# A change to a kernel

A Trainium2 kernel in raw Bass. Each change is traced through the code before it is run; then its result is given, and at the end why.

## The inputs

From the reference program:

~~~python
D_MODEL = 1024
BATCH = 1
SEQ = 512
DEPTH = 2
N_A_LAYERS = DEPTH // 2
N_B_LAYERS = DEPTH - N_A_LAYERS
CONV_WIDTH = 2 * D_MODEL
CONV_KERNEL = 31
N_HEADS = 16
QK_NOPE_DIM = 128
QK_ROPE_DIM = 64
V_HEAD_DIM = 128
KV_LORA_RANK = D_MODEL // 4
Q_LORA_RANK = D_MODEL // 2
ROPE_THETA = 10000.0
Q_BLOCK = 128
LN_EPS = 1e-5
RMS_EPS = 1e-6
MASK_VALUE = -1e30
kernel_name = "yoco_conformer_conv_mla_deepnorm"
_drawn_inputs = setup_inputs
def setup_inputs(seed: int = 0) -> dict:
    key = jax.random.key(seed)
    ks = jax.random.split(key, 20)
    f32 = jnp.float32
    beta = (8.0 * DEPTH) ** -0.25
    E = CONV_WIDTH
    HV = N_HEADS * V_HEAD_DIM
    def dense(k, shape, fan_in, scale=1.0):
        return jax.random.normal(k, shape, f32) * (scale * fan_in ** -0.5)
    def gain(k, shape):
        return 1.0 + 0.02 * jax.random.normal(k, shape, f32)
    def small(k, shape):
        return 0.02 * jax.random.normal(k, shape, f32)
    return {
        "x": jax.random.normal(ks[0], (BATCH, SEQ, D_MODEL), f32),
        "positions": jnp.broadcast_to(jnp.arange(SEQ, dtype=jnp.int32), (BATCH, SEQ)),
        "ln_g": gain(ks[1], (DEPTH, D_MODEL)),
        "ln_b": small(ks[2], (DEPTH, D_MODEL)),
        "a_w_in": dense(ks[3], (N_A_LAYERS, D_MODEL, 3 * E), D_MODEL),
        "a_b_in": small(ks[4], (N_A_LAYERS, 3 * E)),
        "a_conv_w": dense(ks[5], (N_A_LAYERS, CONV_KERNEL, E), CONV_KERNEL),
        "a_conv_b": small(ks[6], (N_A_LAYERS, E)),
        "a_norm_g": gain(ks[7], (N_A_LAYERS, E)),
        "a_norm_b": small(ks[8], (N_A_LAYERS, E)),
        "a_w_out": dense(ks[9], (N_A_LAYERS, E, D_MODEL), E, beta),
        "a_b_out": small(ks[10], (N_A_LAYERS, D_MODEL)),
        "kv_w_down": dense(ks[11], (D_MODEL, KV_LORA_RANK + QK_ROPE_DIM), D_MODEL),
        "kv_norm_g": gain(ks[12], (KV_LORA_RANK,)),
        "kv_w_uk": dense(ks[13], (KV_LORA_RANK, N_HEADS, QK_NOPE_DIM), KV_LORA_RANK),
        "kv_w_uv": dense(ks[14], (KV_LORA_RANK, N_HEADS, V_HEAD_DIM), KV_LORA_RANK),
        "b_w_in": dense(ks[15], (N_B_LAYERS, D_MODEL, Q_LORA_RANK + HV), D_MODEL),
        "b_q_norm_g": gain(ks[16], (N_B_LAYERS, Q_LORA_RANK)),
        "b_w_uq": dense(ks[17], (N_B_LAYERS, Q_LORA_RANK, N_HEADS, QK_NOPE_DIM + QK_ROPE_DIM), Q_LORA_RANK),
        "b_w_out": dense(ks[18], (N_B_LAYERS, HV, D_MODEL), HV, beta),
    }
def setup_inputs(seed=0):
    import zlib
    import numpy as np
    out = dict(_drawn_inputs(seed))
    spreads = {}
    factors = {'a_b_in': 8.0,
     'a_conv_b': 8.0,
     'a_norm_g': 8.0,
     'a_norm_b': 8.0,
     'a_b_out': 4.085,
     'kv_norm_g': 8.0,
     'b_q_norm_g': 8.0}
    for name, (base, spread) in spreads.items():
        noise = np.random.default_rng([zlib.crc32(name.encode()), seed]).standard_normal(out[name].shape)
        drawn = base * np.exp(spread * noise) if base else spread * noise
        out[name] = __import__('jax').numpy.asarray(drawn.astype(out[name].dtype))
    for name, factor in factors.items():
        out[name] = (out[name] * factor).astype(out[name].dtype)
    return out
~~~

## The kernel

This version passes the check below. Parts that the changes do not touch are left out, as marked.

~~~python
from contextlib import ExitStack
import numpy as np
import concourse.bass as bass
from concourse import mybir
F32 = mybir.dt.float32
F32R = mybir.dt.float32r
I32 = mybir.dt.int32
ALU = mybir.AluOpType
ACT = mybir.ActivationFunctionType
P = 128
BANK = 512
DEPTH = 2
D_MODEL = 1024
SEQ = 512
CONV_WIDTH = 2 * D_MODEL
TAPS = 31
PAD = TAPS - 1
N_HEADS = 16
NOPE = 128
ROPE = 64
V_DIM = 128
KV_RANK = D_MODEL // 4
Q_RANK = D_MODEL // 2
ALPHA = (2.0 * DEPTH) ** 0.25
LN_EPS = 1e-5
RMS_EPS = 1e-6
MASK_VALUE = -1e30
MAX_START = -3e38
SM_SCALE = float((NOPE + ROPE) ** -0.5)
ROPE_THETA = 10000.0
KD = D_MODEL // P
CT = CONV_WIDTH // P
RT = SEQ // P
KQ = Q_RANK // P
KV = KV_RANK // P
PAIRS = N_HEADS // 2
HALVES = D_MODEL // BANK
ROUND = 4
ROUNDS = CT // ROUND
CHUNK = KD * P
# ... lines 41 to 43 left out
LATENTS = KV + 1 + KQ
ROPE_CHUNK = LAT0 + KV
BZ0 = LAT0 + LATENTS
FIN0 = BZ0 + N_HEADS
RAW_SLOTS = 2
SLOTS = 4
RESIDENT = SLOTS
UV = 0
QR = UV + KV * 2 * V_DIM
UK = QR + KQ * 2 * ROPE
QN = UK + KV * 2 * NOPE
BUNDLE = QN + KQ * 2 * NOPE
BUNDLE_PARTS = ((UV, UK), (UK, BUNDLE))
V_BIN = 0
V_CONVB = V_BIN + 3 * CT
V_NG = V_CONVB + CT
V_NB = V_NG + CT
V_KVG = V_NB + CT
V_QG = V_KVG + KV
V_ALL = V_QG + KQ
TWO_PI = 2.0 * np.pi
PI_A = 6.28125
PI_B = float(np.float32(np.floor((TWO_PI - PI_A) * 2.0 ** 20) / 2.0 ** 20))
PI_C = float(np.float32(TWO_PI - PI_A - PI_B))
ROUNDER = 1.5 * 2.0 ** 23
PI_SAFE = 3.1415925
def wait(eng, semaphore, value):
    if not isinstance(value, int) or value > 0:
        eng.wait_ge(semaphore, value)
def trunk_kernel(nc, x, positions, ln_g, ln_b, a_w_in, a_b_in, a_conv_w, a_conv_b, a_norm_g,
# ... lines 74 to 85 left out
    with ExitStack() as ctx:
        def sem(name):
            return ctx.enter_context(nc.semaphore(name))
        place = [-(-nc.sbuf_base // 32) * 32]
        def region(words):
            at = place[0]
            place[0] = at + -(-words * 4 // 32) * 32
            assert place[0] <= nc.sbuf_usable_end
            return at
        def at(name, base, offset_words, shape, dtype=F32):
            return nc.alloc_sbuf_tensor_at(name, shape, dtype, offset=base + 4 * offset_words)
        def own(name, shape, dtype=F32):
            words = 1
            for n in shape[1:]:
                words *= n
            return at(name, region(words), 0, shape, dtype)
        TILE = SEQ
# ... lines 103 to 109 left out
        ident = own("ident", [P, P])
# ... lines 111 to 123 left out
        top = own("top", [P, RT])
        neg_top = own("neg_top", [P, RT])
        denom = own("denom", [P, RT])
        waited = own("waited", [P, RT])
        inv_denom = own("inv_denom", [P, RT])
# ... lines 129 to 182 left out
        k_hi = [at(f"k_hi{i}", reg_acc, (0 + i) * TILE, [P, SEQ], F32R) for i in range(2)]
        k_lo = [at(f"k_lo{i}", reg_acc, (2 + i) * TILE, [P, SEQ], F32R) for i in range(2)]
        q_hi = [at(f"q_hi{i}", reg_acc, (4 + i) * TILE, [P, SEQ], F32R) for i in range(2)]
        q_lo = [at(f"q_lo{i}", reg_acc, (6 + i) * TILE, [P, SEQ], F32R) for i in range(2)]
        v_hi = [at(f"v_hi{i}", reg_acc, (8 + 2 * i) * TILE, [P, RT, 2 * V_DIM], F32R) for i in range(2)]
        v_lo = [at(f"v_lo{i}", reg_acc, (12 + 2 * i) * TILE, [P, RT, 2 * V_DIM], F32R) for i in range(2)]
        qr_hi = [at(f"qr_hi{i}", reg_e, i * TILE, [P, SEQ], F32R) for i in range(2)]
        qr_lo = [at(f"qr_lo{i}", reg_e, (2 + i) * TILE, [P, SEQ], F32R) for i in range(2)]
        bundle_raw = at("bundle_raw", reg_xt, 8 * TILE, [P, BUNDLE])
        bundle_hi = [at(f"bundle_hi{i}", reg_w, i * BUNDLE, [P, BUNDLE], F32R) for i in range(2)]
        bundle_lo = [at(f"bundle_lo{i}", reg_w, (2 + i) * BUNDLE, [P, BUNDLE], F32R) for i in range(2)]
        prob_at = [0, 1, 3, 6]
        prob = at("prob", reg_xt, 8 * TILE + BUNDLE, [P, 10 * P])
        pt_hi = at("pt_hi", reg_x, 0, [P, RT, SEQ], F32R)
        pt_lo = at("pt_lo", reg_x, 4 * TILE, [P, RT, SEQ], F32R)
        fg_hi = [at(f"fg_hi{i}", reg_u, i * TILE, [P, SEQ], F32R) for i in range(4)]
        fg_lo = [at(f"fg_lo{i}", reg_u, (4 + i) * TILE, [P, SEQ], F32R) for i in range(4)]
        bank = [ctx.enter_context(nc.psum_tensor(f"bank{i}", [P, BANK], F32)) for i in range(8)]
        x_landed = [sem(f"x_landed{r}") for r in range(RT)]
        small_landed = sem("small_landed")
        w_landed = [sem(f"w_landed{i}") for i in range(RAW_SLOTS)]
        w_hi_ready, w_lo_ready, w_used = sem("w_hi_ready"), sem("w_lo_ready"), sem("w_used")
        consts_ready = sem("consts_ready")
        vec_turned, taps_turned, vec_ready = sem("vec_turned"), sem("taps_turned"), sem("vec_ready")
        taps_hi_ready, taps_lo_ready, taps_ready = sem("taps_hi_ready"), sem("taps_lo_ready"), sem("taps_ready")
# ... lines 208 to 236 left out
        scores_done, masked, neg_top_ready, exp_done, inv_ready, prob_ready = (
            sem("scores_done"), sem("masked"), sem("neg_top_ready"), sem("exp_done"),
            sem("inv_ready"), sem("prob_ready"))
        prob_turned, pt_hi_ready, pt_lo_ready, pv_done, gate_ready = (
            sem("prob_turned"), sem("pt_hi_ready"), sem("pt_lo_ready"), sem("pv_done"), sem("gate_ready"))
        ln_rows_landed = sem("ln_rows_landed")
        stored = sem("stored")
        SMALL_DMAS = 9
        MEAN_AT, VAR_AT = 4, 9
        PROJ_BANK = (7, 5, 6, 7, 5, 5, 6)
        SQUARE_STEPS = (2 * KV - 1, 2 * KV - 1 + 2 * KQ - 1)
        def landed_value(c):
            extra = 16 if isinstance(c, int) and c >= ROPE_CHUNK and (c - ROPE_CHUNK) % RAW_SLOTS == 0 else 0
            return 16 * (c // RAW_SLOTS + 1) + extra
        def heads_loop(eng, step):
            with eng.Fori(0, ROUNDS - 1) as g:
                for s in range(1, ROUND + 1):
                    step(g, s)
            for s in range(1, ROUND):
                step(ROUNDS - 1, s)
        block = ctx.enter_context(nc.Block())
        @block.sync
        def _(sp):
# ... lines 260 to 272 left out
            def raw_free(c):
                wait(sp, w_hi_ready, c - RAW_SLOTS + 1)
                wait(sp, w_lo_ready, c - RAW_SLOTS + 1)
            def load_columns(c, slot, source, column, n=P):
                sp.dma_start(w_raw[slot][:].rearrange("p (k m) -> p k m", m=P),
                             source[:, :, bass.ds(column, P)]).then_inc(w_landed[slot], 16)
            def load_value_gate(j):
                for s in range(ROUND):
                    for w in range(2):
                        raw_free(2 * ROUND * j + 2 * s + w)
                        load_columns(None, w, w_in_a, w * CONV_WIDTH + (ROUND * j + s) * P)
# ... lines 284 to 290 left out
            def load_output_a(k):
                raw_free(OUT0 + k)
                sp.dma_start(w_raw[k % 2][:], w_out_a[k]).then_inc(w_landed[k % 2], 16)
# ... lines 294 to 331 left out
            def load_bundle(p):
                wait(sp, bundle_hi_ready, 2 * p)
                wait(sp, bundle_lo_ready, 2 * p)
                for off, source in ((UK, w_uk), (UV, w_uv)):
                    sp.dma_start(bundle_raw[:, off:off + KV * 2 * NOPE].rearrange("p (k m) -> p k m", k=KV),
# ... lines 337 to 344 left out
            def swap_rotary(p):
                sp.wait_ge(proj_hi_ready, 7 * p + 3)
                for b in range(4):
                    sp.dma_start(qr_swap[32 * b:32 * b + 32, :], qr_raw[32 * (b ^ 1):32 * (b ^ 1) + 32, :]
                                 ).then_inc(q_swapped, 16)
# ... lines 350 to 385 left out
            def split_lo(c, raw, slot):
                pool.wait_ge(w_hi_ready, c + 1)
                wait(pool, w_used, c - SLOTS + 1)
                nc.gpsimd.tensor_tensor(w_lo[slot][:], w_raw[raw][:], w_hi[slot][:].bitcast(F32),
                                        ALU.subtract).then_inc(w_lo_ready, 1)
            def glu(t, slot):
                pool.wait_ge(evacuated, 2 * t + 2)
                nc.gpsimd.tensor_tensor(u[:, bass.ds(t, 1), PAD:].rearrange("p o n -> p (o n)"), val[slot][:], sig[slot][:],
                                        ALU.mult).then_inc(u_ready, 1)
            def value_gate(j):
                for s in range(ROUND):
                    t = ROUND * j + s
                    for w in range(2):
                        split_lo(2 * t + w, w, (2 * s + w) % SLOTS)
                    if not isinstance(t, int) or t > 0:
                        glu(t - 1, (s - 1) % 2)
                    if not isinstance(j, int) or j > 0:
                        if s < 2:
                            conv_matrices(j, s)
                        if s == 2:
                            conv_input_lo(j)
            def conv_matrices(j, part):
                pool.wait_ge(w_used, 2 * ROUND * j - 1)
                lo, hi = (0, TAPS // 2) if part == 0 else (TAPS // 2, TAPS)
                n = hi - lo
                taps = conv_w_hi[:, bass.ds(j * (ROUND * TAPS) - TAPS + lo, n)].bitcast(F32)
                nc.gpsimd.tensor_tensor(diag_hi[:, lo:hi, :],
                                        ident[:].unsqueeze(1).broadcast_to([P, n, P]),
                                        taps.unsqueeze(2).broadcast_to([P, n, P]),
                                        ALU.mult).then_inc(diag_hi_ready, 1)
            def conv_input_lo(j):
                pool.wait_ge(cu_hi_ready, j)
                nc.gpsimd.tensor_tensor(cu_lo[:], u[:, bass.ds(ROUND * j - 1, 1), :].rearrange("p o n -> p (o n)"),
                                        cu_hi[:].bitcast(F32), ALU.subtract).then_inc(cu_lo_ready, 1)
# ... lines 420 to 432 left out
            def rstd_of_row(n):
                pool.wait_ge(var_row_ready, n + 1)
                nc.gpsimd.tensor_scalar(rstd_row[:, 0:1], mean_var[:, 1:2], LN_EPS, None, ALU.add
                                        ).then_inc(rstd_step, 1)
                pool.wait_ge(rstd_step, n + 1)
                nc.gpsimd.tensor_tensor(rstd_row[:, 1:2], rstd_row[:, 0:1], minus_half[:], ALU.pow
                                        ).then_inc(rstd_row_ready, 1)
            def add_ln_bias(n, r, rows):
                pool.wait_ge(row_scaled, n + 1)
                nc.gpsimd.tensor_tensor(res[:, r, :], res[:, r, :], rows[:, 1, :], ALU.add
                                        ).then_inc(row_ready, 1)
# ... lines 444 to 463 left out
            def split_bundle_lo(p, slot):
                for part, (lo, hi) in enumerate(BUNDLE_PARTS):
                    pool.wait_ge(bundle_hi_ready, 2 * p + part + 1)
                    nc.gpsimd.tensor_tensor(bundle_lo[slot][:, lo:hi], bundle_raw[:, lo:hi],
                                            bundle_hi[slot][:, lo:hi].bitcast(F32), ALU.subtract
                                            ).then_inc(bundle_lo_ready, 1)
            def rotate(p, slot):
                pool.wait_ge(q_swapped, 64 * (p + 1))
                nc.gpsimd.tensor_tensor(qr_raw[:], qr_raw[:], cos[:], ALU.mult).then_inc(rope_step, 1)
                nc.gpsimd.tensor_tensor(qr_swap[:], qr_swap[:], sin[:], ALU.mult).then_inc(rope_step, 1)
                pool.wait_ge(rope_step, 2 * p + 2)
                nc.gpsimd.tensor_tensor(qr_raw[:], qr_raw[:], qr_swap[:], ALU.add).then_inc(qr_rotated, 1)
                pool.wait_ge(qr_hi_ready, p + 1)
                nc.gpsimd.tensor_tensor(qr_lo[slot][:], qr_raw[:], qr_hi[slot][:].bitcast(F32), ALU.subtract
                                        ).then_inc(qr_lo_ready, 1)
# ... lines 479 to 496 left out
        def _(act):
# ... lines 498 to 509 left out
            def split_hi(c, raw, slot, landed):
                act.wait_ge(w_landed[raw], landed)
                wait(act, w_used, c - SLOTS + 1)
                nc.scalar.activation(w_hi[slot][:], w_raw[raw][:], ACT.Copy).then_inc(w_hi_ready, 1)
            def keep_value_gate(t, s):
                wait(act, u_ready, t - 1)
                act.wait_ge(w_used, 2 * t + 1)
                nc.scalar.activation(val[s % 2][:], bank[2 * s % 4][:], ACT.Identity,
                                     bias=vec[:, bass.ds(V_BIN + t, 1)]).then_inc(evacuated, 1)
                act.wait_ge(w_used, 2 * t + 2)
                nc.scalar.activation(sig[s % 2][:], bank[(2 * s + 1) % 4][:], ACT.Sigmoid,
                                     bias=vec[:, bass.ds(V_BIN + CT + t, 1)]).then_inc(evacuated, 1)
# ... lines 522 to 535 left out
            def conv_matrices(j, part):
                if part == 0:
                    act.wait_ge(w_used, 2 * ROUND * j - 1)
                for k in range(*((0, TAPS // 2) if part == 0 else (TAPS // 2, TAPS))):
                    nc.scalar.activation(
                        diag_lo[:, k, :], ident[:], ACT.Copy,
                        scale=conv_w_lo[:, bass.ds(j * (ROUND * TAPS) - TAPS + k, 1)].bitcast(F32)
                    ).then_inc(diag_lo_ready, 1)
            def conv_input_hi(j):
                act.wait_ge(u_ready, ROUND * j)
                nc.scalar.activation(cu_hi[:], u[:, bass.ds(ROUND * j - 1, 1), :].rearrange("p o n -> p (o n)"),
                                     ACT.Copy).then_inc(cu_hi_ready, 1)
            def keep_conv(j):
                act.wait_ge(pe_conv_done, j)
                nc.scalar.activation(acc[:, bass.ds(ROUND * j - 1, 1), :].rearrange("p o n -> p (o n)"), bank[6][:],
                                     ACT.Identity, bias=vec[:, bass.ds(V_CONVB + ROUND * j - 1, 1)]
                                     ).then_inc(pe_conv_kept, 1)
# ... lines 553 to 562 left out
            def keep_z(i):
                act.wait_ge(w_used, Z0 + i + 1)
                nc.scalar.activation(z_a[:, i, :], bank[i % 4][:], ACT.Silu,
                                     bias=vec[:, V_BIN + 2 * CT + i:V_BIN + 2 * CT + i + 1]
                                     ).then_inc(evacuated, 1)
            def z_split(i):
                c = Z0 + i
                split_hi(c, c % 2, c % SLOTS, landed_value(c))
            def square(t):
                act.wait_ge(centered, t + 1)
                wait(act, vsum_done, t - 1)
                nc.scalar.activation(sq[t % 2][:], acc[:, t, :], ACT.Square).then_inc(squared, 1)
            def branch_silu(t):
                act.wait_ge(scaled, t + 1)
                nc.scalar.activation(acc[:, t, :], acc[:, t, :], ACT.Silu,
                                     bias=vec[:, V_NB + t:V_NB + t + 1], scale=vec[:, V_NG + t:V_NG + t + 1]
                                     ).then_inc(silu_done, 1)
            def branch_hi(k):
                act.wait_ge(gated, k + 1)
                nc.scalar.activation(g_hi[:, k, :], acc[:, k, :], ACT.Copy).then_inc(g_hi_ready, 1)
            SILU_AT = VAR_AT + 2
            for i in range(CT):
# ... lines 585 to 631 left out
            def keep_latent(n):
                act.wait_ge(w_used, LAT0 + n + 1)
                nc.scalar.activation(lat[:, n, :], bank[n % 4][:], ACT.Copy).then_inc(evacuated, 1)
            def keep_gate(i):
                act.wait_ge(w_used, BZ0 + i + 1)
                nc.scalar.activation(gate[:, i, :], bank[(LATENTS + i) % 4][:], ACT.Silu).then_inc(evacuated, 1)
            def latent_hi(m, out_ap, in_ap):
                act.wait_ge(lat_scaled, m + 1)
                nc.scalar.activation(out_ap, in_ap, ACT.Copy).then_inc(lat_hi_ready, 1)
            for n in range(2, LATENTS + N_HEADS):
                c = LAT0 + n
# ... lines 643 to 661 left out
            def split_bundle_hi(p, slot):
                act.wait_ge(bundle_landed, 96 * (p + 1))
                wait(act, proj_done, 7 * (p - 1))
                for lo, hi in BUNDLE_PARTS:
                    nc.scalar.activation(bundle_hi[slot][:, lo:hi], bundle_raw[:, lo:hi], ACT.Copy
                                         ).then_inc(bundle_hi_ready, 1)
            def keep_pair(p, slot):
                for half in range(2):
                    act.wait_ge(proj_done, 7 * p + half + 1)
                    nc.scalar.activation(v_hi[slot][:, 2 * half:2 * half + 2, :],
                                         bank[PROJ_BANK[half]][:].rearrange("p (t n) -> p t n", t=2), ACT.Copy
                                         ).then_inc(proj_hi_ready, 1)
                act.wait_ge(proj_done, 7 * p + 3)
                wait(act, qr_lo_ready, p)
                nc.scalar.activation(qr_raw[:], bank[PROJ_BANK[2]][:], ACT.Copy).then_inc(proj_hi_ready, 1)
            def keep_head(p, e):
                for n, tile in ((0, k_hi), (1, q_hi)):
                    act.wait_ge(proj_done, 7 * p + 3 + 2 * e + n + 1)
                    nc.scalar.activation(tile[e][:], bank[PROJ_BANK[3 + 2 * e + n]][:], ACT.Copy
                                         ).then_inc(proj_hi_ready, 1)
            def rotary_hi(p, slot):
                act.wait_ge(qr_rotated, p + 1)
                nc.scalar.activation(qr_hi[slot][:], qr_raw[:], ACT.Copy).then_inc(qr_hi_ready, 1)
            def exps(h):
                act.wait_ge(neg_top_ready, h + 1)
                for b in range(RT):
                    n = (b + 1) * P
                    block_ = prob[:, prob_at[b] * P:prob_at[b] * P + n]
                    nc.scalar.activation(block_, block_, ACT.Exp, bias=neg_top[:, b:b + 1], scale=SM_SCALE,
                                         accum_out=denom[:, b:b + 1]).then_inc(exp_done, 1)
            def transposed_hi(h):
                for b in range(RT):
                    act.wait_ge(prob_turned, RT * h + b + 1)
                    nc.scalar.activation(pt_hi[:, 0:b + 1, b * P:(b + 1) * P],
                                         bank[2 + b % 2][:, 0:(b + 1) * P].rearrange("p (k n) -> p k n", k=b + 1),
                                         ACT.Copy).then_inc(pt_hi_ready, 1)
            act.wait_ge(w_used, FIN0)
            split_bundle_hi(0, 0)
            split_bundle_hi(1, 1)
            keep_pair(0, 0)
            keep_head(0, 0)
            rotary_hi(0, 0)
            keep_head(0, 1)
            exps(0)
            keep_pair(1, 1)
            transposed_hi(0)
            def head(g, s):
                h = ROUND * g + s
# ... lines 710 to 726 left out
            for k in range(CT):
                c = FIN0 + k
                split_hi(c, c % 2, c % SLOTS, landed_value(c))
                act.wait_ge(gate_ready, k + 1)
                wait(act, w_used, c - SLOTS + 1)
                nc.scalar.activation(fg_hi[k % 4][:], gate[:, k, :], ACT.Copy).then_inc(g_hi_ready, 1)
        @block.vector
        def _(dve):
# ... lines 735 to 737 left out
            def chained(instruction):
                instruction.then_inc(table_step, 1)
                steps[0] += 1
                dve.wait_ge(table_step, steps[0])
# ... lines 742 to 753 left out
            chained(nc.vector.tensor_scalar(angle[:], angle[:], PI_SAFE, -PI_SAFE, ALU.min, ALU.max))
            nc.vector.tensor_scalar(angle[:], angle[:], freq[:, 1:2], None, ALU.mult).then_inc(angles_ready, 1)
            for q in range(2 * RT):
                r, half = q // 2, q % 2
                dve.wait_ge(xt_hi_ready, q + 1)
                cut = (slice(None), slice(4 * half, 4 * half + 4), slice(r * P, (r + 1) * P))
                nc.vector.tensor_tensor(xt_lo[cut], bank[q % 4][:].rearrange("p (k n) -> p k n", k=4),
                                        xt_hi[cut].bitcast(F32), ALU.subtract).then_inc(xt_lo_ready, 1)
                if q == 1:
                    dve.wait_ge(taps_hi_ready, 1)
                    nc.vector.tensor_copy(conv_w[:], bank[4][:, 0:CT * TAPS]).then_inc(taps_ready, 1)
                    nc.vector.tensor_tensor(conv_w_lo[:], bank[4][:, 0:CT * TAPS], conv_w_hi[:].bitcast(F32),
                                            ALU.subtract).then_inc(taps_lo_ready, 1)
            DVE_TILES = ROUND - 1
            def convolve(first, count, done):
                dve.wait_ge(u_ready, first + count)
                for k in range(TAPS):
                    for i in range(count):
# ... lines 772 to 782 left out
            def add_to_csum(t, n):
                wait(dve, csum_done, n)
                nc.vector.tensor_tensor(csum[:], csum[:], acc[:, bass.ds(t, 1), :].rearrange("p o n -> p (o n)"),
                                        ALU.add).then_inc(csum_done, 1)
            def convolve_round(j):
                convolve(ROUND * j, DVE_TILES, DVE_TILES * TAPS * j)
                for i in range(DVE_TILES):
                    dve.wait_ge(tap_done, DVE_TILES * TAPS * (j + 1) - DVE_TILES + i + 1)
                    add_to_csum(ROUND * j + i, ROUND * j - 1 + i)
                dve.wait_ge(pe_conv_kept, j)
                add_to_csum(ROUND * j - 1, ROUND * j - 1 + DVE_TILES)
# ... lines 794 to 808 left out
            for t in range(CT + 2):
# ... lines 810 to 813 left out
                if t >= 2:
                    dve.wait_ge(squared, t - 1)
                    wait(dve, vsum_done, t - 2)
                    nc.vector.tensor_tensor(vsum[:], vsum[:], sq[t % 2][:], ALU.add).then_inc(vsum_done, 1)
            stat_count = [0]
            def stat(instruction):
                instruction.then_inc(stat_step, 1)
                stat_count[0] += 1
                dve.wait_ge(stat_step, stat_count[0])
            def refined_rstd(var, std, t, rstd, ready):
                stat(nc.vector.reciprocal(rstd, std))
                stat(nc.vector.tensor_tensor(t, rstd, rstd, ALU.mult))
                stat(nc.vector.tensor_tensor(t, t, var, ALU.mult))
                stat(nc.vector.tensor_scalar(t, t, -0.5, 1.5, ALU.mult, ALU.add))
                nc.vector.tensor_tensor(rstd, rstd, t, ALU.mult).then_inc(ready, 1)
# ... lines 829 to 835 left out
            def gate_branch(t):
                dve.wait_ge(silu_done, t + 1)
                dve.wait_ge(evacuated, Z0 + t + 1)
                nc.vector.tensor_tensor(acc[:, t, :], acc[:, t, :], z_a[:, t, :], ALU.mult).then_inc(gated, 1)
            def branch_lo(t):
                dve.wait_ge(g_hi_ready, t + 1)
                nc.vector.tensor_tensor(g_lo[:, t, :], acc[:, t, :], g_hi[:, t, :].bitcast(F32), ALU.subtract
                                        ).then_inc(g_lo_ready, 1)
# ... lines 844 to 850 left out
            def row_norm(n, r, rows, scale):
                dve.wait_ge(y_done, n + 1)
                for half in range(HALVES):
                    cut = res[:, r, half * BANK:(half + 1) * BANK]
                    nc.vector.scalar_tensor_tensor(out=cut, in0=cut, scalar=scale, in1=bank[2 * r + half][:],
                                                   op0=ALU.mult, op1=ALU.add).then_inc(y_step, 1)
                wait(dve, row_scaled, n)
                for half in range(HALVES):
                    dve.wait_ge(y_step, 5 * n + half + 1)
# ... lines 860 to 864 left out
                nc.vector.tensor_scalar(res[:, r, :], res[:, r, :], mean_var[:, 0:1], rstd_row[:, 1:2],
                                        ALU.subtract, ALU.mult).then_inc(y_step, 1)
                dve.wait_ge(y_step, 5 * n + 5)
                nc.vector.tensor_tensor(res[:, r, :], res[:, r, :], rows[:, 0, :], ALU.mult
                                        ).then_inc(row_scaled, 1)
            def turned_lo(q):
                r, half = q // 2, q % 2
                cut = (slice(None), slice(4 * half, 4 * half + 4), slice(r * P, (r + 1) * P))
                dve.wait_ge(ht_hi_ready, q + 1)
                nc.vector.tensor_tensor(ht_lo[cut], bank[q][:].rearrange("p (k n) -> p k n", k=4),
                                        ht_hi[cut].bitcast(F32), ALU.subtract).then_inc(ht_lo_ready, 1)
            dve.wait_ge(res_ready, RT)
            for r in range(RT):
# ... lines 878 to 886 left out
            def b_next(instruction):
                instruction.then_inc(b_step, 1)
                bcount[0] += 1
                dve.wait_ge(b_step, bcount[0])
# ... lines 891 to 914 left out
                    nc.vector.tensor_tensor(lat[:, KV, :], lat[:, KV, :], k_swap[:], ALU.add).then_inc(lat_scaled, 1)
                    continue
                gain = V_KVG + m if m < KV else V_QG + m - KV - 1
                nc.vector.scalar_tensor_tensor(out=lat[:, m, :], in0=lat[:, m, :], scalar=vec[:, gain:gain + 1],
                                               in1=b_rstd[:, 0 if m < KV else 1, :], op0=ALU.mult, op1=ALU.mult
                                               ).then_inc(lat_scaled, 1)
            for m in range(LATENTS):
                dve.wait_ge(lat_hi_ready, m + 1)
                hi, lo = ((ckv_hi[:, m, :], ckv_lo[:, m, :]) if m < KV else (kr_hi[:], kr_lo[:]) if m == KV
                          else (cq_hi[:, m - KV - 1, :], cq_lo[:, m - KV - 1, :]))
                nc.vector.tensor_tensor(lo, lat[:, m, :], hi.bitcast(F32), ALU.subtract).then_inc(lat_lo_ready, 1)
            def mask_scores(h):
                for b in range(RT):
                    n = (b + 1) * P
                    dve.wait_ge(scores_done, RT * h + b + 1)
                    nc.vector.memset(waited[:, b:b + 1], 0.0)
                    nc.vector.tensor_tensor_reduce(prob[:, prob_at[b] * P:prob_at[b] * P + n], bank[b % 2][:, 0:n],
                                                   mask[:, SEQ - n:SEQ], 1.0, MAX_START, ALU.add, ALU.max,
                                                   top[:, b:b + 1]).then_inc(masked, 1)
                dve.wait_ge(masked, RT * h + RT)
                nc.vector.tensor_scalar(neg_top[:], top[:], -SM_SCALE, None, ALU.mult).then_inc(neg_top_ready, 1)
            def normalise(h):
                dve.wait_ge(exp_done, RT * (h + 1))
                nc.vector.reciprocal(inv_denom[:], denom[:]).then_inc(inv_ready, 1)
                dve.wait_ge(inv_ready, h + 1)
                for b in range(RT):
                    block_ = prob[:, prob_at[b] * P:(prob_at[b] + b + 1) * P]
                    nc.vector.tensor_scalar(block_, block_, inv_denom[:, b:b + 1], None, ALU.mult
                                            ).then_inc(prob_ready, 1)
            def pair_lo(p, slot):
                for half in range(2):
                    dve.wait_ge(proj_hi_ready, 7 * p + half + 1)
                    cut = (slice(None), slice(2 * half, 2 * half + 2), slice(None))
                    nc.vector.tensor_tensor(v_lo[slot][cut], bank[PROJ_BANK[half]][:].rearrange("p (t n) -> p t n", t=2),
                                            v_hi[slot][cut].bitcast(F32), ALU.subtract).then_inc(proj_lo_ready, 1)
            def head_lo(p, e):
                for n, (hi, lo) in enumerate(((k_hi, k_lo), (q_hi, q_lo))):
                    dve.wait_ge(proj_hi_ready, 7 * p + 3 + 2 * e + n + 1)
                    nc.vector.tensor_tensor(lo[e][:], bank[PROJ_BANK[3 + 2 * e + n]][:], hi[e][:].bitcast(F32),
                                            ALU.subtract).then_inc(proj_lo_ready, 1)
            def transposed_lo(h):
                for b in range(RT):
                    dve.wait_ge(pt_hi_ready, RT * h + b + 1)
                    cut = (slice(None), slice(0, b + 1), slice(b * P, (b + 1) * P))
                    nc.vector.tensor_tensor(pt_lo[cut], bank[2 + b % 2][:, 0:(b + 1) * P].rearrange(
                        "p (k n) -> p k n", k=b + 1), pt_hi[cut].bitcast(F32), ALU.subtract
                    ).then_inc(pt_lo_ready, 1)
            def gate_head(h):
                dve.wait_ge(pv_done, h + 1)
                tile = gate[:, bass.ds(h, 1), :].rearrange("p o n -> p (o n)")
                nc.vector.tensor_tensor(tile, bank[4][:], tile, ALU.mult).then_inc(gate_ready, 1)
            dve.wait_ge(consts_ready, 6)
            dve.wait_ge(w_used, FIN0)
            pair_lo(0, 0)
            head_lo(0, 0)
            head_lo(0, 1)
            mask_scores(0)
            normalise(0)
            pair_lo(1, 1)
# ... lines 974 to 1000 left out
        def _(pe):
            def product(out_ap, parts, start, stop):
                last = None
                for n, (s_hi, s_lo, m_hi, m_lo) in enumerate(parts):
                    for m, (a, b) in enumerate(((s_lo, m_hi), (s_hi, m_lo), (s_hi, m_hi))):
                        last = nc.tensor.matmul(out_ap, a, b, start=(start and n == 0 and m == 0),
                                                stop=(stop and n == len(parts) - 1 and m == 2))
                return last
            pe.wait_ge(consts_ready, 6)
            for r in range(RT):
                pe.wait_ge(x_landed[r], 16)
                for half in range(2):
                    q = 2 * r + half
                    wait(pe, xt_lo_ready, q - 3)
                    for k in range(4):
                        last = nc.tensor.transpose(bank[q % 4][:, k * P:(k + 1) * P],
                                                   x_in[:, r, (4 * half + k) * P:(4 * half + k + 1) * P], ident[:])
                    last.then_inc(x_turned, 1)
                if r == 0:
                    pe.wait_ge(small_landed, 16 * SMALL_DMAS)
                    for t in range(CT):
                        last = nc.tensor.transpose(bank[4][:, t * TAPS:(t + 1) * TAPS],
                                                   taps_raw[:, t * P:(t + 1) * P], ident[0:TAPS, 0:TAPS])
                    last.then_inc(taps_turned, 1)
                    nc.tensor.transpose(bank[5][:, 0:V_ALL], vec_raw[:], ident[0:V_ALL, 0:V_ALL]
                                        ).then_inc(vec_turned, 1)
            def columns(c, slot, out_bank, bank_free, hi, lo):
                pe.wait_ge(w_hi_ready, c + 1)
                pe.wait_ge(w_lo_ready, c + 1)
                wait(pe, evacuated, bank_free)
                parts = [(w_hi[slot][:, k * P:(k + 1) * P], w_lo[slot][:, k * P:(k + 1) * P],
                          hi[:, k, :], lo[:, k, :]) for k in range(KD)]
                product(bank[out_bank][:], parts, True, True).then_inc(w_used, 1)
            def value_gate(j):
                for s in range(ROUND):
                    for w in range(2):
                        c = 2 * ROUND * j + 2 * s + w
                        columns(c, (2 * s + w) % SLOTS, (2 * s + w) % 4, c - 3, xt_hi, xt_lo)
                    if s == 2 and (not isinstance(j, int) or j > 0):
                        convolve(j)
            def convolve(j):
                pe.wait_ge(diag_hi_ready, 2 * j)
                pe.wait_ge(diag_lo_ready, TAPS * j)
                pe.wait_ge(cu_lo_ready, j)
                pe.wait_ge(evacuated, 2 * ROUND * j)
                parts = [(diag_hi[:, k, :], diag_lo[:, k, :], cu_hi[:, k:k + SEQ], cu_lo[:, k:k + SEQ])
                         for k in range(TAPS)]
                product(bank[6][:], parts, True, True).then_inc(pe_conv_done, 1)
            pe.wait_ge(xt_lo_ready, 2 * RT)
            value_gate(0)
            with pe.Fori(1, ROUNDS) as j:
                value_gate(j)
            for i in range(CT):
                if i == 3:
                    convolve(ROUNDS)
                if i == MEAN_AT:
                    pe.wait_ge(csum_done, CT)
                    nc.tensor.matmul(bank[7][:], ones[:], csum[:], start=True, stop=True).then_inc(mean_done, 1)
                if i == VAR_AT:
                    pe.wait_ge(vsum_done, CT)
                    nc.tensor.matmul(bank[7][:], ones[:], vsum[:], start=True, stop=True).then_inc(var_done, 1)
                columns(Z0 + i, i % SLOTS, i % 4, Z0 + i - 3, xt_hi, xt_lo)
            def output_projection(c0, hi, lo, ring, banks_free):
                def tile(k, r):
                    c = c0 + k
                    cut = slice(r * P, (r + 1) * P)
                    for half in range(HALVES):
                        cols = slice(half * BANK, (half + 1) * BANK)
                        last = product(bank[2 * r + half][:],
                                       [(hi(k)[:, cut], lo(k)[:, cut], w_hi[c % SLOTS][:, cols], w_lo[c % SLOTS][:, cols])],
                                       k == 0, k == CT - 1)
                    return last
                def arrive(k):
                    pe.wait_ge(w_hi_ready, c0 + k + 1)
                    pe.wait_ge(w_lo_ready, c0 + k + 1)
                    pe.wait_ge(g_lo_ready, ring * CT + k + 1)
                for k in range(CT - RESIDENT):
                    arrive(k)
                    for r in range(RT):
                        if k == 0 and r in banks_free:
                            pe.wait_ge(*banks_free[r])
                        last = tile(k, r)
                    last.then_inc(w_used, 1)
                for r in range(RT):
                    for k in range(CT - RESIDENT, CT):
# ... lines 1086 to 1088 left out
                        if r == RT - 1 and k < CT - 1:
                            last.then_inc(w_used, 1)
                    last.then_inc(y_done, 1)
            output_projection(OUT0, lambda k: g_hi[:, k, :], lambda k: g_lo[:, k, :], 0,
                              {0: (evacuated, OUT0 - 2), 1: (evacuated, OUT0), 3: (var_ready, 1)})
            if only_a:
                return
            for q in range(2 * RT):
                r, half = q // 2, q % 2
                pe.wait_ge(row_ready, r + 1)
                for k in range(4):
                    last = nc.tensor.transpose(bank[q][:, k * P:(k + 1) * P],
                                               res[:, r, (4 * half + k) * P:(4 * half + k + 1) * P], ident[:])
                    if q == k == 0:
                        last.then_inc(w_used, 1)
                last.then_inc(h_turned, 1)
            pe.wait_ge(ht_lo_ready, 2 * RT)
            for n in range(LATENTS):
                c = LAT0 + n
                columns(c, c % SLOTS, n % 4, OUT0 + n - 3 if n >= 4 else 0, ht_hi, ht_lo)
            def gate_round(j):
                for s in range(ROUND):
                    c = BZ0 + ROUND * j + s
                    columns(c, (BZ0 + s) % SLOTS, (LATENTS + s) % 4,
                            OUT0 + LATENTS + ROUND * j + s - 3, ht_hi, ht_lo)
# ... lines 1114 to 1120 left out
            def project_pair(p, slot):
# ... lines 1122 to 1124 left out
                for half in range(2):
                    wait(pe, proj_lo_ready, 6 * p - 3 if half == 0 else 6 * p - 1)
                    for t in range(2):
                        cut = slice((2 * half + t) * P, (2 * half + t + 1) * P)
                        last = product(bank[PROJ_BANK[half]][:, t * 2 * V_DIM:(t + 1) * 2 * V_DIM],
                                       [(ckv_hi[:, k, cut], ckv_lo[:, k, cut], bh[:, cols[k]], bl[:, cols[k]])
                                        for k in range(KV)], True, True)
                    last.then_inc(proj_done, 1)
                wait(pe, proj_lo_ready, 6 * p)
                cols = [slice(QR + k * 2 * ROPE, QR + (k + 1) * 2 * ROPE) for k in range(KQ)]
                product(bank[PROJ_BANK[2]][:], [(bh[:, cols[k]], bl[:, cols[k]], cq_hi[:, k, :], cq_lo[:, k, :])
# ... lines 1136 to 1144 left out
                if e == 0:
                    pe.wait_ge(proj_lo_ready, 6 * p + 2)
                else:
                    pe.wait_ge(proj_hi_ready, 7 * p + 3)
                cols = [slice(QN + k * 2 * NOPE + e * NOPE, QN + k * 2 * NOPE + (e + 1) * NOPE) for k in range(KQ)]
                product(bank[PROJ_BANK[4 + 2 * e]][:],
                        [(bh[:, cols[k]], bl[:, cols[k]], cq_hi[:, k, :], cq_lo[:, k, :]) for k in range(KQ)],
                        True, True).then_inc(proj_done, 1)
            def scores(h, p, e, slot):
                pe.wait_ge(proj_lo_ready, 6 * p + 4 + 2 * e)
                pe.wait_ge(qr_lo_ready, p + 1)
                half = slice(e * ROPE, (e + 1) * ROPE)
                for b in range(RT):
                    n = (b + 1) * P
                    cut = slice(b * P, n)
                    wait(pe, masked, RT * h + b - 1)
                    product(bank[b % 2][:, 0:n],
                            [(q_hi[e][:, cut], q_lo[e][:, cut], k_hi[e][:, 0:n], k_lo[e][:, 0:n]),
                             (qr_hi[slot][half, cut], qr_lo[slot][half, cut], kr_hi[half, 0:n], kr_lo[half, 0:n])],
                            True, True).then_inc(scores_done, 1)
            def turn(h):
                for b in range(RT):
                    pe.wait_ge(prob_ready, RT * h + b + 1)
                    wait(pe, pt_lo_ready, RT * h + b - 1)
                    for k in range(b + 1):
                        last = nc.tensor.transpose(bank[2 + b % 2][:, k * P:(k + 1) * P],
                                                   prob[:, (prob_at[b] + k) * P:(prob_at[b] + k + 1) * P], ident[:])
                    last.then_inc(prob_turned, 1)
            def attend(h, e, slot):
                pe.wait_ge(pt_lo_ready, RT * (h + 1))
                wait(pe, gate_ready, h)
                cols = slice(e * V_DIM, (e + 1) * V_DIM)
                for k in range(RT):
                    last = product(bank[4][:, k * P:], [(v_hi[slot][:, k, cols], v_lo[slot][:, k, cols],
                                                        pt_hi[:, k, k * P:], pt_lo[:, k, k * P:])],
                                   k == 0, k == RT - 1)
                last.then_inc(pv_done, 1)
            pe.wait_ge(lat_lo_ready, LATENTS)
            pe.wait_ge(b_var_ready, 2)
# ... lines 1184 to 1208 left out
INPUTS = ["x", "positions", "ln_g", "ln_b", "a_w_in", "a_b_in", "a_conv_w", "a_conv_b", "a_norm_g",
          "a_norm_b", "a_w_out", "a_b_out", "kv_w_down", "kv_norm_g", "kv_w_uk", "kv_w_uv", "b_w_in",
          "b_q_norm_g", "b_w_uq", "b_w_out"]
def kernel(**inputs):
# ... lines 1213 to 1218 left out
    pair = _np.arange(0, ROPE, 2, dtype=_np.float32) / _np.float32(ROPE)
    table = _np.ones((P, 2), _np.float32)
    table[:, 0] = _np.tile(_np.power(_np.float32(ROPE_THETA), -pair), 4)
    table[:, 1] = _np.tile(_np.repeat(_np.array([-1.0, 1.0], _np.float32), ROPE // 2), 2)
    arrays["in_rope_freq_dram"] = table
    args = [nc.dram_tensor(name, a.shape, _mybir.dt.from_np(a.dtype), kind="ExternalInput").ap()
            for name, a in arrays.items()]
    args.append(nc.dram_tensor("out_0_dram", (1, SEQ, D_MODEL), _mybir.dt.float32, kind="ExternalOutput").ap())
# ... lines 1227 to 1229 left out
~~~

## The check

Each version is built for the chip and then run in the instruction-level simulator with its race detector on. The run must end, and the outputs must be finite and agree with the reference within bounds. A version can fail by a data race, a semaphore race, a deadlock, NaN or inf, wrong values, a read of memory that it has not written, or a refusal by the build. The simulator fills memory that was never written with NaN and refuses most reads of bytes that still belong to an earlier tile.

## Change 1, to the kernel above

~~~diff
--- before.py
+++ after.py
@@ -192,6 +192,8 @@
         bundle_hi = [at(f"bundle_hi{i}", reg_w, i * BUNDLE, [P, BUNDLE], F32R) for i in range(2)]
         bundle_lo = [at(f"bundle_lo{i}", reg_w, (2 + i) * BUNDLE, [P, BUNDLE], F32R) for i in range(2)]
         prob_at = [0, 1, 3, 6]
+        score_order = (3, 2, 1, 0)
+        turn_groups = (((3, 0),), ((2, 0), (0, 3 * P)), ((1, 0),))
         prob = at("prob", reg_xt, 8 * TILE + BUNDLE, [P, 10 * P])
         pt_hi = at("pt_hi", reg_x, 0, [P, RT, SEQ], F32R)
         pt_lo = at("pt_lo", reg_x, 4 * TILE, [P, RT, SEQ], F32R)
@@ -683,18 +685,20 @@
                 act.wait_ge(qr_rotated, p + 1)
                 nc.scalar.activation(qr_hi[slot][:], qr_raw[:], ACT.Copy).then_inc(qr_hi_ready, 1)
             def exps(h):
-                act.wait_ge(neg_top_ready, h + 1)
-                for b in range(RT):
+                for i, b in enumerate(score_order):
+                    if i % 2 == 0:
+                        act.wait_ge(neg_top_ready, 2 * h + i // 2 + 1)
                     n = (b + 1) * P
                     block_ = prob[:, prob_at[b] * P:prob_at[b] * P + n]
                     nc.scalar.activation(block_, block_, ACT.Exp, bias=neg_top[:, b:b + 1], scale=SM_SCALE,
                                          accum_out=denom[:, b:b + 1]).then_inc(exp_done, 1)
             def transposed_hi(h):
-                for b in range(RT):
-                    act.wait_ge(prob_turned, RT * h + b + 1)
-                    nc.scalar.activation(pt_hi[:, 0:b + 1, b * P:(b + 1) * P],
-                                         bank[2 + b % 2][:, 0:(b + 1) * P].rearrange("p (k n) -> p k n", k=b + 1),
-                                         ACT.Copy).then_inc(pt_hi_ready, 1)
+                for g, group in enumerate(turn_groups):
+                    act.wait_ge(prob_turned, 3 * h + g + 1)
+                    for b, first in group:
+                        nc.scalar.activation(pt_hi[:, 0:b + 1, b * P:(b + 1) * P],
+                                             bank[3 - g][:, first:first + (b + 1) * P].rearrange(
+                                                 "p (k n) -> p k n", k=b + 1), ACT.Copy).then_inc(pt_hi_ready, 1)
             act.wait_ge(w_used, FIN0)
             split_bundle_hi(0, 0)
             split_bundle_hi(1, 1)
@@ -924,23 +928,27 @@
                           else (cq_hi[:, m - KV - 1, :], cq_lo[:, m - KV - 1, :]))
                 nc.vector.tensor_tensor(lo, lat[:, m, :], hi.bitcast(F32), ALU.subtract).then_inc(lat_lo_ready, 1)
             def mask_scores(h):
-                for b in range(RT):
+                for i, b in enumerate(score_order):
                     n = (b + 1) * P
-                    dve.wait_ge(scores_done, RT * h + b + 1)
+                    dve.wait_ge(scores_done, RT * h + i + 1)
                     nc.vector.memset(waited[:, b:b + 1], 0.0)
-                    nc.vector.tensor_tensor_reduce(prob[:, prob_at[b] * P:prob_at[b] * P + n], bank[b % 2][:, 0:n],
+                    nc.vector.tensor_tensor_reduce(prob[:, prob_at[b] * P:prob_at[b] * P + n], bank[i % 2][:, 0:n],
                                                    mask[:, SEQ - n:SEQ], 1.0, MAX_START, ALU.add, ALU.max,
                                                    top[:, b:b + 1]).then_inc(masked, 1)
-                dve.wait_ge(masked, RT * h + RT)
-                nc.vector.tensor_scalar(neg_top[:], top[:], -SM_SCALE, None, ALU.mult).then_inc(neg_top_ready, 1)
+                    if i % 2 == 1:
+                        dve.wait_ge(masked, RT * h + i + 1)
+                        nc.vector.tensor_scalar(neg_top[:, b:b + 2], top[:, b:b + 2], -SM_SCALE, None, ALU.mult
+                                                ).then_inc(neg_top_ready, 1)
             def normalise(h):
-                dve.wait_ge(exp_done, RT * (h + 1))
-                nc.vector.reciprocal(inv_denom[:], denom[:]).then_inc(inv_ready, 1)
-                dve.wait_ge(inv_ready, h + 1)
-                for b in range(RT):
-                    block_ = prob[:, prob_at[b] * P:(prob_at[b] + b + 1) * P]
-                    nc.vector.tensor_scalar(block_, block_, inv_denom[:, b:b + 1], None, ALU.mult
-                                            ).then_inc(prob_ready, 1)
+                for half, blocks in enumerate(((3, 2), (0, 1))):
+                    dve.wait_ge(exp_done, RT * h + 2 * half + 2)
+                    pair = slice(min(blocks), min(blocks) + 2)
+                    nc.vector.reciprocal(inv_denom[:, pair], denom[:, pair]).then_inc(inv_ready, 1)
+                    dve.wait_ge(inv_ready, 2 * h + half + 1)
+                    for b in blocks:
+                        block_ = prob[:, prob_at[b] * P:(prob_at[b] + b + 1) * P]
+                        nc.vector.tensor_scalar(block_, block_, inv_denom[:, b:b + 1], None, ALU.mult
+                                                ).then_inc(prob_ready, 1)
             def pair_lo(p, slot):
                 for half in range(2):
                     dve.wait_ge(proj_hi_ready, 7 * p + half + 1)
@@ -953,12 +961,15 @@
                     nc.vector.tensor_tensor(lo[e][:], bank[PROJ_BANK[3 + 2 * e + n]][:], hi[e][:].bitcast(F32),
                                             ALU.subtract).then_inc(proj_lo_ready, 1)
             def transposed_lo(h):
-                for b in range(RT):
-                    dve.wait_ge(pt_hi_ready, RT * h + b + 1)
-                    cut = (slice(None), slice(0, b + 1), slice(b * P, (b + 1) * P))
-                    nc.vector.tensor_tensor(pt_lo[cut], bank[2 + b % 2][:, 0:(b + 1) * P].rearrange(
-                        "p (k n) -> p k n", k=b + 1), pt_hi[cut].bitcast(F32), ALU.subtract
-                    ).then_inc(pt_lo_ready, 1)
+                n = 0
+                for g, group in enumerate(turn_groups):
+                    for b, first in group:
+                        dve.wait_ge(pt_hi_ready, RT * h + n + 1)
+                        n += 1
+                        cut = (slice(None), slice(0, b + 1), slice(b * P, (b + 1) * P))
+                        nc.vector.tensor_tensor(pt_lo[cut], bank[3 - g][:, first:first + (b + 1) * P].rearrange(
+                            "p (k n) -> p k n", k=b + 1), pt_hi[cut].bitcast(F32), ALU.subtract
+                        ).then_inc(pt_lo_ready, 1)
             def gate_head(h):
                 dve.wait_ge(pv_done, h + 1)
                 tile = gate[:, bass.ds(h, 1), :].rearrange("p o n -> p (o n)")
@@ -1154,21 +1165,26 @@
                 pe.wait_ge(proj_lo_ready, 6 * p + 4 + 2 * e)
                 pe.wait_ge(qr_lo_ready, p + 1)
                 half = slice(e * ROPE, (e + 1) * ROPE)
-                for b in range(RT):
+                for i, b in enumerate(score_order):
                     n = (b + 1) * P
                     cut = slice(b * P, n)
-                    wait(pe, masked, RT * h + b - 1)
-                    product(bank[b % 2][:, 0:n],
+                    wait(pe, masked, RT * h + i - 1)
+                    if i == 1:
+                        wait(pe, pt_lo_ready, RT * h)
+                    product(bank[i % 2][:, 0:n],
                             [(q_hi[e][:, cut], q_lo[e][:, cut], k_hi[e][:, 0:n], k_lo[e][:, 0:n]),
                              (qr_hi[slot][half, cut], qr_lo[slot][half, cut], kr_hi[half, 0:n], kr_lo[half, 0:n])],
                             True, True).then_inc(scores_done, 1)
             def turn(h):
-                for b in range(RT):
-                    pe.wait_ge(prob_ready, RT * h + b + 1)
-                    wait(pe, pt_lo_ready, RT * h + b - 1)
-                    for k in range(b + 1):
-                        last = nc.tensor.transpose(bank[2 + b % 2][:, k * P:(k + 1) * P],
-                                                   prob[:, (prob_at[b] + k) * P:(prob_at[b] + k + 1) * P], ident[:])
+                n = 0
+                for g, group in enumerate(turn_groups):
+                    for b, first in group:
+                        n += 1
+                        pe.wait_ge(prob_ready, RT * h + n)
+                        for k in range(b + 1):
+                            last = nc.tensor.transpose(bank[3 - g][:, first + k * P:first + (k + 1) * P],
+                                                       prob[:, (prob_at[b] + k) * P:(prob_at[b] + k + 1) * P],
+                                                       ident[:])
                     last.then_inc(prob_turned, 1)
             def attend(h, e, slot):
                 pe.wait_ge(pt_lo_ready, RT * (h + 1))
~~~

### Trace

1. Hunks in order.
- Tables: adds `score_order = (3, 2, 1, 0)` and `turn_groups = (((3,0),), ((2,0),(0,3*P)), ((1,0),))`.
- `exps`: new block order, two waits on `neg_top_ready` per head; touches `prob`, `neg_top`, `denom`.
- `transposed_hi`: three groups, `bank[3 - g]`, `prob_turned` at `3 * h + g + 1`, four `pt_hi_ready`.
- `mask_scores`: trip i reads `bank[i % 2]`; `neg_top` is written in two halves.
- `normalise`: two halves, two `inv_ready` per head, blocks 3, 2, 0, 1.
- `transposed_lo`: same groups and banks as the ACT side.
- `scores`: reversed order, new wait `pt_lo_ready >= RT * h` at i == 1.
- `turn`: three groups in banks 3, 2, 1; the wait on `pt_lo_ready` is removed.

2. Table and shapes. Trips i = 0..3 take b = 3, 2, 1, 0 in banks 0, 1, 0, 1, at widths 512, 384, 256, 128. Turn groups fill bank 3 columns 0:512, bank 2 columns 0:384 and 384:512, bank 1 columns 0:256. All fit 512 fp32. `prob_at` 0, 1, 3, 6 keeps the `prob` blocks disjoint. No operand changes engine or memory kind.

3. `neg_top`. At i = 1, b = 2: wait `masked >= 4h+2`, then columns 2:4 are written from `top[:, 2:4]`, both filled by trips 0 and 1. At i = 3, b = 0: wait 4h+4, columns 0:2. ACT waits 2h+1 before blocks 3, 2 and 2h+2 before blocks 1, 0. For h = 0 the values are 1, 2; for h = 7, 15, 16; for h = 15, 31, 32. Could head h+1 overwrite `neg_top[:, 2:4]` while head h still reads it? The second half of `normalise(h)` waits `exp_done >= 4h+4` earlier on the DVE queue, so both halves are free.

4. `denom` and `inv_denom`. Half 0 waits `exp_done >= 4h+2`, which covers blocks 3 and 2, and takes slice 2:4. Half 1 waits 4h+4 and takes 0:2. ACT may write `denom` columns 1 and 0 while DVE reads 2:4; these bytes are disjoint. The reciprocal-to-scale dependence has its own wait, `inv_ready` 2h+1 then 2h+2. The next head's `denom[:, 3]` write waits `neg_top_ready` 2h+3, after the reciprocal completed.

5. `prob_ready` order. DVE produces 3, 2, 0, 1. PE consumes `turn_groups` with n = 1 for block 3, 2 for block 2, 3 for block 0, 4 for block 1. The tuple `(0, 1)` in `normalise` matches, so no transpose takes an unnormalised block. For h = 15 the last wait is 64, equal to the 16 × 4 increments.

6. Removed wait in `turn`. What keeps PE off bank 3 while `transposed_lo(h-1)` reads it? `turn(h)` needs `prob_ready` of head h, which depends on `scores(h)`, so `scores(h)` precedes it on the in-order PE queue. There `wait(pe, pt_lo_ready, RT * h)` requires all four subtractions of head h-1. That covers banks 3, 2 and 1. At h = 0 it is skipped; the gate evacuations of banks 0..3 are ordered through `proj_lo_ready`, whose ACT copies follow `keep_gate`.

7. Bank 1 now has two uses. `turn(h)` group 2 writes it after `prob_ready >= 4h+4`, which follows `masked >= 4h+4`, so the score reads are finished. `scores(h+1)` writes bank 1 first at i = 1, exactly where the new wait stands. Trip 0 writes bank 0 after `masked >= 4h+3`, covering head h's trip 2, the last reader of bank 0.

8. Could the new wait deadlock? The body of `head` and the PE order near the end are left out. If `turn(h-1)` precedes `scores(h)`, the old wait for `pt_lo_ready` inside `turn` already forced `transposed_lo(h-1)` ahead of `mask_scores(h)` on DVE, and the new wait is met. The printed ACT code issues `transposed_hi(0)` before `head`. No cycle shows in the printed lines; the unseen order is not guessed at.

9. `prob` reuse at head h+1 follows the same PE order as before: the first mask write waits `scores_done` of the next head. The final projection writes banks 0..7, but it cannot precede `attend(15)`, which accumulates in bank 4 and waits `pt_lo_ready >= 64`.

10. ACT against DVE in a shared bank. For g = 1 one wait, `prob_turned >= 3h+2`, releases two ACT copies from bank 2: block 2 from columns 0:384, then block 0 from 384:512. The first copy raises `pt_hi_ready` to 4h+2. DVE then passes `dve.wait_ge(pt_hi_ready, RT * h + n + 1)` with n = 1 and reads bank 2 columns 0:384 on the same partitions. ACT has no wait between the copies. Does anything keep ACT's read of columns 384:512 from overlapping it? ACT never waits on `pt_lo_ready` there, and DVE waits only for the first copy. Nothing does.

11. Is read against read a fault? The Trainium skill's PSUM page says that ScalarE and VectorE reading one bank and quadrant at once raise `PSUM_COLLISION`, even at disjoint columns, and that readers mostly get wrong data. The old code avoided this: ACT's following copy used the other bank, and its return to bank 2 needed `prob_turned` for b = 2, which waited for DVE's subtraction of b = 0. The new pair recurs in every head once DVE reaches it promptly. Whether the race detector counts read pairs is not shown.

12. Groups 0 and 2 hold one block each, so their banks see ACT first and DVE after. During group 1, PE writes bank 1, clear of both readers.

13. Weighing: counts, column halves and PE-side bank reuse close. The remaining fault is the unordered ACT and DVE access to bank 2, a bank conflict under the stated hardware rule. If read pairs are not checked, the values are right and the version would pass; that keeps the forecast close.

Verdict before the run: it fails with a data race (chance of passing: 45 in 100).

### Result

The version failed with a data race.

~~~text
PsumBankConflict: PSUM bank conflict (core 0): DVE READ(bank2) and the earlier Activation READ(bank2) both use PSUM bank 2, partitions 0-31, and nothing orders them: the earlier instruction is Activation instruction #393 and engine DVE is only synchronized with Activation instructions through #392.
Prior Instruction I-2124 : ACT Activation out=[dt.float32r@pt_hi_153_set:[[2048, 128], [1, 128]]] in=[dt.float32@bank2_set+384:[[512, 128], [1, 128]], 0, 1, 0] func=ActivationFunctionType.Copy  update:S[pt_hi_ready]++1
Current Instruction I-4670 : DVE TensorTensor wait:S[pt_hi_ready]>=2 out=[dt.float32r@pt_lo_154_set+256:[[2048, 128], [512, 3], [1, 128]]] in=[dt.float32@bank2_set:[[512, 128], [1, 384]], dt.float32@pt_hi_153_set+256:[[2048, 128], [512, 3], [1, 128]]] op=AluOpType.subtract  update:S[pt_lo_ready]++1
~~~

## Trying a fix

Step 10 found this fault. Activation instruction #393 is the copy of block 0, `bank2_set+384`; the DVE subtraction with `wait:S[pt_hi_ready]>=2` is block 2 of head 0, synchronized only through #392. DVE must wait for the whole group; groups 0 and 2 hold single blocks.

~~~diff
--- before.py
+++ after.py
@@ -964,7 +964,7 @@
                 n = 0
                 for g, group in enumerate(turn_groups):
+                    n += len(group)
+                    dve.wait_ge(pt_hi_ready, RT * h + n)
                     for b, first in group:
-                        dve.wait_ge(pt_hi_ready, RT * h + n + 1)
-                        n += 1
                         cut = (slice(None), slice(0, b + 1), slice(b * P, (b + 1) * P))
                         nc.vector.tensor_tensor(pt_lo[cut], bank[3 - g][:, first:first + (b + 1) * P].rearrange(
~~~

The DVE waits become 4h+1, 4h+3 and 4h+4, so both ACT copies from bank 2 finish before either subtraction reads it. ACT has no wait between those copies, so no cycle arises, and every increment stays. ACT then moves to bank 1 while DVE reads bank 2. The remaining risk is the left-out order of heads, on which the wait at `i == 1` in `scores` depends; a later hidden conflict is possible but less likely. Chance of passing: 87 in 100.

The patched version passed the check.

The run confirms that the waits 4h+1, 4h+3 and 4h+4 clear the check without a deadlock; the patched version was not run on a chip. The patch cures the fault: both ACT copies from bank 2 finish before DVE reads it. It gives up only the overlap of ACT's block 0 copy with DVE's block 2 subtraction, and keeps the rest of the change.

## Why change 1 failed

The deciding rule is the Trainium skill's, on its PSUM page: it goes by bank and quadrant, so disjoint columns do not help and reads count. Before the change, the alternation of banks and the PE wait on `pt_lo_ready` kept ACT's next read of a bank behind DVE's subtraction from it.

A chip is exposed too: that page measures ScalarE against VectorE reads of one bank and quadrant as `PSUM_COLLISION`, mostly with wrong data for the readers. Whether these two overlap in time on a chip is not run.

The trace in hindsight. The forecast before the run was right, at 45 in 100. Steps 10 and 11 decided it, and they hold: one found the missing order, the other the rule and the earlier protection.

The result settles the doubt in steps 11 and 13: the detector does count two reads. Step 8 rested partly on the left-out `head`; the patched version keeps the PE wait it examined and ends without deadlock. No second fault showed.

To carry over. When two blocks are packed into one PSUM bank that two engines drain in turn, check that every access of one engine is ordered against every access of the other that falls in the same bank and quadrant, reads included. Disjoint columns do not replace that order. The wait may stand on either engine: here DVE waits for both ACT copies.
